# A change to a kernel

A Trainium2 kernel in raw Bass. Each change is traced through the code before it is run; then its result is given, and at the end why.

## The inputs

From the reference program:

~~~python
D_MODEL = 1024
BATCH = 1
SEQ = 256
DEPTH = 2
N_MIXERS = 2
N_A = (DEPTH + 1) // 2
N_B = DEPTH // 2
D_FF = 2816
LRU_WIDTH = D_MODEL
LRU_HEADS = 16
LRU_HEAD_DIM = LRU_WIDTH // LRU_HEADS
LRU_C = 8.0
CONV_WIDTH = 4
SG_WIDTH = D_MODEL
SG_HEADS = 8
SG_HEAD_DIM = SG_WIDTH // SG_HEADS
CHUNK = 128
NORM_EPS = 1e-6
N_META = 16
ATT_HEAD_DIM = 64
ATT_HEADS = D_MODEL // ATT_HEAD_DIM
ATT_KV_HEADS = ATT_HEADS // 8
ATT_WIDTH = ATT_HEADS * ATT_HEAD_DIM
ATT_KV_WIDTH = ATT_KV_HEADS * ATT_HEAD_DIM
WINDOW = 128
ATT_BLOCK = 128
ROT_DIM = ATT_HEAD_DIM // 4
ROPE_THETA = 500000.0
M_HEADS = 4
M_V_DIM = D_MODEL // M_HEADS
M_QK_DIM = M_V_DIM // 2
M_WIDTH = M_HEADS * M_V_DIM
M_QK_WIDTH = M_HEADS * M_QK_DIM
CHUNK_2 = 64
CONV_K = 4
MIX_WIDTH = ATT_WIDTH + M_WIDTH
SPLIT_SIZES = (ATT_WIDTH, ATT_KV_WIDTH, ATT_KV_WIDTH, ATT_WIDTH,
               M_QK_WIDTH, M_QK_WIDTH, M_WIDTH, M_HEADS, M_HEADS, M_WIDTH, M_WIDTH)
IN_WIDTH = sum(SPLIT_SIZES)
EPS = 1e-6
def setup_inputs(seed=0):
    out = dict(first_inputs(seed))
    for name, value in second_inputs(seed + 1).items():
        if name != "x":
            out[name + "_2"] = value
    return out
def setup_inputs(seed=0):
    import zlib
    import numpy as np
    out = dict(_drawn_inputs(seed))
    spreads = {}
    factors = {'rec_gate_a_b': 8.0,
     'rec_gate_x_b': 8.0,
     'sg_v_norm': 3.509,
     'norm_g_2': 8.0,
     'attn_q_norm_g_2': 8.0,
     'attn_k_norm_g_2': 8.0,
     'attn_sink_2': 8.0,
     'mlstm_conv_b_2': 46.096,
     'mlstm_b_i_2': 64.0,
     'mlstm_out_norm_g_2': 8.0}
    for name, (base, spread) in spreads.items():
        noise = np.random.default_rng([zlib.crc32(name.encode()), seed]).standard_normal(out[name].shape)
        drawn = base * np.exp(spread * noise) if base else spread * noise
        out[name] = __import__('jax').numpy.asarray(drawn.astype(out[name].dtype))
    for name, factor in factors.items():
        out[name] = (out[name] * factor).astype(out[name].dtype)
    return out
~~~

## The kernel

This version passes the check below. Parts that the changes do not touch are left out, as marked.

~~~python
import numpy as np
import concourse.bass as bass
from concourse import mybir
from contextlib import ExitStack
P = 128
D = 1024
NC8 = D // P
SEQ = 256
META = 16
L = META + SEQ
FF = 2816
NF = FF // P
DEPTH = 2
KU = 4
CU = 256
RING = 4
# ... lines 17 to 78 left out
    for _n, _k in _rows:
        PAR[_n] = (_t, _r, _k)
        _r += _k
def plan():
    units, pairs, phases = [], [], {}
    def phase(name, src, layer, rows, cols):
        ub, pb = len(units), len(pairs)
        for c0 in cols:
            ks = []
            k = 0
            while k < rows:
                n = min(KU, rows - k) if rows - k != 6 else 3
                ks.append((k, n))
                k += n
            pairs.append([(len(units) + j, k0, n) for j, (k0, n) in enumerate(ks)])
            units.extend((src, layer, k0, n, c0) for k0, n in ks)
        phases[name] = (ub, pb, len(cols))
    wide = range(0, D, CU)
    for l in range(DEPTH):
        for f in (1, 2):
            gate_up = [c + s * FF for c in range(0, FF, CU) for s in (0, 1)]
            phase(f"in{l}{f}", f"ffn{f}_w_in", l, NC8, gate_up)
            phase(f"out{l}{f}", f"ffn{f}_w_out", l, NF, wide)
            if f == 1:
                m = ("rec", "sg")[l]
                phase(m + "_b", m + "_w_in", 0, NC8, [D + c for c in wide])
                phase(m + "_a", m + "_w_in", 0, NC8, wide)
                phase(m + "_out", m + "_w_out", 0, NC8, wide)
    for l in range(DEPTH):
        for n, c in (("kv", [C_KV]), ("mif", [C_MIF]), ("aq", [C_AQ + c for c in wide]),
                     ("mqk", [C_MQK + c for c in wide]), ("mv", [C_MV + c for c in wide]),
                     ("mo", [C_MO + c for c in wide]), ("ag", [C_AG + c for c in wide]),
                     ("mg", [C_MG + c for c in wide])):
            phase(f"{n}{l}", "w_in_2", l, NC8, c)
        phase(f"proj{l}", "w_out_2", l, 2 * NC8, wide)
    return units, pairs, phases
UNITS, PAIRS, PHASES = plan()
STREAM = ("kv", "mif", "aq", "mqk", "mv", "mo", "ag", "mg")
STREAM_UNITS = sum(2 * PHASES[n + "0"][2] for n in STREAM)
ITEMS = [(g, hd) for g in range(2) for hd in [None, *range(8 * g, 8 * g + 8)]]
VISITS = {u: [] for u in range(STREAM_UNITS)}
for _c in range(9):
    VISITS[5 if _c == 0 else 7 + 2 * ((_c - 1) // 2)].append(("turn", _c))
VISITS[14].append(("rs", 0))
VISITS[15].append(("rt", 0))
VISITS[16].append(("rt", 1))
VISITS[17].append(("kx", 0))
for _c in range(6):
    VISITS[14 + 2 * (_c // 2)].append(("silu", _c))
DOUBLE = (22, 26, 30, 32)
for _v, _u in enumerate(sorted([*range(18, 35), *DOUBLE])):
    VISITS[_u].append(("att", _v))
assert _v == len(ITEMS) + 2
VISITS[24].append(("silu", 6))
VISITS[25].append(("silu", 7))
for _c in range(8):
    VISITS[23 + _c].append(("mvt", _c))
for _h in range(M_H):
    for _s, _at in enumerate((34, 36, 37, 39)):
# ... lines 138 to 143 stand in the diff
                attn_q_norm_g_2, attn_k_norm_g_2, attn_sink_2, mlstm_conv_w_2, mlstm_conv_b_2, mlstm_b_i_2,
                mlstm_b_f_2, mlstm_out_norm_g_2, w_out_2, out):
    fp32, fp32r = mybir.dt.float32, mybir.dt.float32r
    ALU, ACT = mybir.AluOpType, mybir.ActivationFunctionType
    MUL, ADD, SUB, MAX, MIN = ALU.mult, ALU.add, ALU.subtract, ALU.max, ALU.min
    dram = dict(ffn1_w_in=ffn1_w_in, ffn1_w_out=ffn1_w_out, ffn2_w_in=ffn2_w_in, ffn2_w_out=ffn2_w_out,
                rec_w_in=rec_w_in, rec_w_out=rec_w_out, sg_w_in=sg_w_in, sg_w_out=sg_w_out, w_in_2=w_in_2,
                w_out_2=w_out_2)
    NU = len(UNITS)
    with ExitStack() as ctx:
        def sb(name, shape, dt=fp32):
            return ctx.enter_context(nc.sbuf_tensor(name, shape, dt))
        def sem(name):
            return ctx.enter_context(nc.semaphore(name))
        ctx.enter_context(nc.allow_non_contiguous_dma(reason="gate columns and biases of a few elements"))
        raw = sb("raw", [P, RING, KU, CU])
        w_hi = sb("w_hi", [P, RING, KU, CU], fp32r)
        w_lo = sb("w_lo", [P, RING, KU, CU], fp32r)
        h = sb("h", [P, NC8, L])
        x_hi = sb("x_hi", [P, NC8 * L], fp32r)
        x_lo = sb("x_lo", [P, NC8 * L], fp32r)
        y_hi = sb("y_hi", [P, NF * SEQ], fp32r)
        y_lo = sb("y_lo", [P, NF * SEQ], fp32r)
        con = sb("con", [P, CONST_ALL])
        ones = sb("ones", [P, P])
        par_rows = sb("par_rows", [P, 2, P])
        par = sb("par", [P, 2, P])
        rstd = sb("rstd", [P, L])
        rms = sb("rms", [P, L])
        sumsq = sb("sumsq", [P, L])
        sq = sb("sq", [P, L])
        epsc = sb("epsc", [P, 1])
        root_of_eps = sb("root_of_eps", [P, 1])
        work = sb("work", [P, WORK_SLOTS * L])
        pre = sb("pre", [P, 2, L + 3])
        bank = [ctx.enter_context(nc.psum_tensor(f"bank{i}", [P, 512], fp32)) for i in range(8)]
        def cst(name, rows=P):
            return con[0:rows, CONST_AT[name]:CONST_AT[name] + CONST_W[name]]
        ident, tri = cst("ident"), cst("tri")
        def pcol(name, k, rows=P):
            t, r, _ = PAR[name]
            return par[0:rows, t, r + k:r + k + 1]
        at = [0]
        def region(slots, width=L):
            o = at[0]
            at[0] += slots * width
            assert at[0] <= WORK_SLOTS * L, at[0]
            return work[:, o:o + slots * width].rearrange("p (c n) -> p c n", n=width)
        ffn_t, ffn_s, ffn_r, ffn_h = (region(2, SEQ) for _ in range(4))
        mixer_at = at[0]
        rec_t, rec_s = (work[:, o * SEQ:(o + 4) * SEQ].rearrange("p (c n) -> p c n", n=SEQ) for o in (0, 4))
        rec_y, rec_x, rec_a, rec_g = (region(NC8, SEQ) for _ in range(4))
        rec_p = region(NC8, SEQ + 3)
        blocks_a, blocks_x = region(NC8, P), region(NC8, P)
        decay = region(12, NC8)
        ws_raw, ws_t, bs_all = region(NC8, P), region(NC8, P), region(NC8, P)
        at[0] = mixer_at
        sg_u, sg_v, sg_s = (region(NC8, SEQ) for _ in range(3))
        v_tok = region(2, D)
        sg_r = region(8, 2)
        at[0] = 0
        q = region(NC8)
        qk_at = at[0]
        qk = region(NC8)
        k_att, k_swap, v_att = region(1)[:, 0], region(1)[:, 0], region(1)[:, 0]
        mv = region(NC8)
        mvt = region(3, D)
        prob = region(2, AW)
        score = region(2, MW)
        norm_at = at[0]
        norms = region(4, NT * NR)
        pt = region(2, AW)
        own_at = at[0]
        va_z = region(3, VZ)
        q_tail = region(2, P)
        cos_g = region(2)
        rot_g = region(2, P)
        qsq = score[:, :, 0:L]
        qc, qs = pt[:, :, 0:L], prob[:, :, 0:L]
        r_t = region(1)[:, 0]
        att_s = region(12, 4)
        g_row = region(6)
        g_tok = region(3, 8)
        den_s = region(8, 4)
        s_b = work[:, own_at:own_at + L]
        diag = work[:, own_at + L:own_at + L + 3 * P].rearrange("p (c n) -> p c n", n=P)
        k_up = cos_g
        m_arg, m_pt = score[:, 0, :], score[:, 1, :]
        pt_at = norm_at - MW
        def wide_qk(c, a):
            return work[:, qk_at + c * L + a:qk_at + c * L + a + FULL]
        def wide_pt(at_):
            return work[:, pt_at + at_:pt_at + at_ + FULL]
        n_sq = pt[:, :, 0:L]
        gate_x, gate_t = prob[:, :, 0:L], region(2)
        exp_b, m_b = gate_t[:, 0, :], gate_t[:, 1, :]
        g_x2 = cos_g
        sinks = sb("sinks", [P, DEPTH * ATT_H])
        sink_tail = sb("sink_tail", [P, 2 * DEPTH])
        neg_sinks = sb("neg_sinks", [P, DEPTH * ATT_H])
        neg_tail = sb("neg_tail", [P, 2 * DEPTH])
        gbias = sb("gbias", [4, 2 * DEPTH])
        xrow = work[:, 0:3 * D].rearrange("p (t n) -> p t n", n=D)
        orow = work[:, 0:2 * D].rearrange("p (t n) -> p t n", n=D)
# ... lines 248 to 253 stand in the diff
        act_hi = sem("act_hi")
        act_ready = sem("act_ready")
        act_new = sem("act_new")
        silu_done, gate_scaled = sem("silu_done"), sem("gate_scaled")
        meta_loaded, meta_t, meta_read, padded = (sem(n) for n in ("meta_loaded", "meta_t", "meta_read", "padded"))
        par_loaded, con_loaded, x_loaded, blk_loaded, sg_loaded, first_par = (
            sem(n) for n in ("par_loaded", "con_loaded", "x_loaded", "blk_loaded", "sg_loaded", "first_par"))
        ones_set, zero_set, cleared = sem("ones_set"), sem("zero_set"), sem("cleared")
        par_t, par_ready, xt_done, xt_read = sem("par_t"), sem("par_ready"), sem("xt_done"), sem("xt_read")
        sq_done, last_sq, sum_done, rms_done = sem("sq_done"), sem("last_sq"), sem("sum_done"), sem("rms_done")
        pool_ch, dch, ach = sem("pool_ch"), sem("dch"), sem("ach")
        final_new, fin_sq, fin_sum = sem("final_new"), sem("fin_sq"), sem("fin_sum")
        decay_e, decay_v = sem("decay_e"), sem("decay_v")
        conv_new, gates_mm, gates_sig, gated_in, ax_new, a2_new, mult2, mult_new = (
            sem(n) for n in ("conv_new", "gates_mm", "gates_sig", "gated_in", "ax_new", "a2_new", "mult2", "mult_new"))
        rec_gelu, rec_bx, scanned = sem("rec_gelu"), sem("rec_bx"), sem("scanned")
        sg_gelu, sg_sqs, sg_sum, sg_rms = sem("sg_gelu"), sem("sg_sqs"), sem("sg_sum"), sem("sg_rms")
        ws_tr, ws_read, vt_tr, vt_read, sg_mm, sg_read = (
            sem(n) for n in ("ws_tr", "ws_read", "vt_tr", "vt_read", "sg_mm", "sg_read"))
        cos_ready, qsq_new, qc_new, turn_mm, q_ready = (
            sem(n) for n in ("cos_ready", "qsq_new", "qc_new", "turn_mm", "q_ready"))
        rs_new, rt_mm, rt_read, k_ready, tail_new = (
            sem(n) for n in ("rs_new", "rt_mm", "rt_read", "k_ready", "tail_new"))
        kx_mm, kx_read, k_swapped = sem("kx_mm"), sem("kx_read"), sem("k_swapped")
        s_mm, s_max, s_exp, s_rec, s_prob0, s_prob = (
            sem(n) for n in ("s_mm", "s_max", "s_exp", "s_rec", "s_prob0", "s_prob"))
        s_tr, s_pt, s_pv, s_out = sem("s_tr"), sem("s_pt"), sem("s_pv"), sem("s_out")
        g_nx, g_e, g_cm, g_exp = sem("g_nx"), sem("g_e"), sem("g_cm"), sem("g_exp")
        tap0, conv2_new, qk_tanh, qk_new, mt_tr, mt_read = (
            sem(n) for n in ("tap0", "conv2_new", "qk_tanh", "qk_new", "mt_tr", "mt_read"))
        m_bc, m_qk, m_arg_new, m_exp_new, m_pt_new = (
            sem(n) for n in ("m_bc", "m_qk", "m_arg_new", "m_exp_new", "m_pt_new"))
        m_num, m_sq, m_den, m_ms, ms_read = sem("m_num"), sem("m_sq"), sem("m_den"), sem("m_ms"), sem("ms_read")
        m_diag, m_bb, m_sb, m_hm = sem("m_diag"), sem("m_bb"), sem("m_sb"), sem("m_hm")
        gate_act, ot_tr, stored = sem("gate_act"), sem("ot_tr"), sem("stored")
        ot_read = [sem(f"ot_read{g}") for g in range(4)]
        block = ctx.enter_context(nc.Block())
        def xview(t, k, n):
            return t[:, k * n:(k + 1) * n]
        SPLITS = {}
        cnt = 0
        for name, k in [("x_in01", 8), ("y_out01", NF), ("x_rec_b", 8), ("y_rec_out", 8), ("x_in02", 8), ("y_out02", NF),
                        ("x_in11", 8), ("y_out11", NF), ("x_sg_b", 8), ("y_sg_out", 8), ("x_in12", 8), ("y_out12", NF),
                        ("x_kv0", 8), ("y_proj0", 16), ("x_kv1", 8), ("y_proj1", 16)]:
            SPLITS[name] = cnt
            cnt += k
        def units_of(pair):
            return PAIRS[pair]
        SG_LOADS = 16 * (3 + 16 * DEPTH + 3)
        @block.sync
        def _(sp):
            sp.dma_start(con[:, 0:P], consts[:, 0:P]).then_inc(con_loaded, 16)
            t, r, k = PAR["ffn1_norm"]
            sp.dma_start(par_rows[r:r + k, t, :], ffn1_norm.rearrange("l (c p) -> (l c) p", p=P)).then_inc(first_par, 16)
            sp.dma_start(xrow[0:META, 2, :], meta_2).then_inc(meta_loaded, 16)
            for t in range(2):
                sp.dma_start(xrow[:, t, :], x[0, t * P:(t + 1) * P, :]).then_inc(x_loaded, 16)
            rows = dict(ffn1_norm=ffn1_norm, ffn2_norm=ffn2_norm, mix_norm=mix_norm,
# ... lines 312 to 328 left out
            def load(U, src, wait):
                n = UNITS[U][3]
                if wait is not None:
                    sp.wait_ge(lo_made, wait)
                sp.dma_start(raw[:, U % RING, 0:n, :], src).then_inc(w_loaded[U % RING], 16)
# ... lines 334 to 348 left out
            def straight(name, first=0):
                ub, pb, npairs = PHASES[name]
                for pr in range(pb + first, pb + npairs):
                    for U, _, n in PAIRS[pr]:
                        src, l, k0, n, c0 = UNITS[U]
# ... lines 354 to 357 left out
                        if name.startswith("mif"):
                            sp.wait_ge(lo_made, U - RING + 1)
                            for g in range(2):
                                sp.dma_start(raw[:, U % RING, 0:n, 32 * g:32 * g + 4],
                                             a[k0 * P:(k0 + n) * P, c0 + 4 * g:c0 + 4 * g + 4].rearrange(
                                                 "(k p) n -> p k n", p=P)).then_inc(w_loaded[U % RING], 16)
                            continue
                        load(U, a[k0 * P:(k0 + n) * P, c0:c0 + CU].rearrange("(k p) n -> p k n", p=P),
                             U - RING + 1 if U >= RING else None)
            def gate_up(name):
                ub, pb, _ = PHASES[name]
                src, l, _, _, _ = UNITS[ub]
                cols = dram[src][l].rearrange("(s k p) (f j n) -> s f j p k n", k=KU, p=P, f=2, n=CU)
                first = 1 if ub == 0 else 0
                def turn(i):
                    for j in range(4):
                        U = ub + j
                        wait = U - RING + 1 + 4 * i
                        load(U, cols[j % 2, j // 2, i], None if isinstance(i, int) and wait <= 0 else wait)
# ... lines 377 to 388 left out
            for n in ("rec_b", "rec_a", "rec_out"):
# ... lines 390 to 407 left out
        MIF_UNITS = {U for l in range(DEPTH) for U, _, _ in PAIRS[PHASES[f"mif{l}"][1]]}
        LANDED = {}
        _c = [0] * RING
        for U in range(NU):
            _c[U % RING] += 32 if U in MIF_UNITS else 16
            LANDED[U] = _c[U % RING]
        LOOPED = {name: PHASES[name] for name in ("in01", "in02", "in11", "in12")}
        @block.tensor
        def _(pe):
            mm = nc.tensor.matmul
            def unit(U, k0, n, pair, npair_off, xs, N, first, last, ready, off, tiles=2, wide_x=False,
                     mid=None):
                hi, lo = xs
                pe.wait_ge(lo_made, U + 1 + off)
                s = U % RING
                for m in range(tiles):
                    T = 2 * pair + m
                    acc = bank[T % 4][:, 0:N]
                    if first and not (isinstance(off, int) and T - 3 + off // 2 <= 0):
                        pe.wait_ge(tile_read, T - 3 + tile_off(off))
                    for j in range(n):
# ... lines 429 to 431 left out
                        wh, wl = (t[:, s, j, m * P:(m + 1) * P] for t in (w_hi, w_lo))
# ... lines 433 to 444 left out
            def tile_off(off):
                return off // 2 if isinstance(off, int) else off_half[0]
# ... lines 447 to 459 left out
            def in_phase(name, n, ready):
                ub, pb, _ = PHASES[name]
# ... lines 462 to 472 left out
            def out_phase(name, ready, N=SEQ, after=None):
                ub, pb, npairs = PHASES[name]
# ... lines 475 to 512 left out
            pb = PHASES["rec_b"][1]
            for p in range(8):
                def after(j, r0=2 * p):
# ... lines 516 to 520 left out
                    if r0 + j in GATES_AT:
                        gate_products(GATES_AT.index(r0 + j))
# ... lines 523 to 528 left out
            ub, pb, _ = PHASES["sg_b"]
# ... lines 530 to 537 left out
            ub, pb, _ = PHASES["sg_a"]
# ... lines 539 to 582 left out
            for l in range(DEPTH):
# ... lines 584 to 680 left out
                def mvt_chunk(c):
                    n = NC8 * l + c
                    pe.wait_ge(tile_read, 2 * PHASES[f"mv{l}"][1] + c + 1)
# ... lines 684 to 759 left out
                for ph in STREAM:
                    pb = PHASES[f"{ph}{l}"][1]
                    narrow = l == DEPTH - 1 and ph in ("aq", "mo", "ag", "mg")
                    for p in range(PHASES[f"{ph}{l}"][2]):
                        pair(pb + p, xs, SEQ if narrow else L, ready=SPLITS[f"x_kv{l}"] if ph == "kv" else None,
                             after=visits, tiles=1 if ph == "mif" else 2, wide_x=narrow, mid=mid)
                pb = PHASES[f"proj{l}"][1]
# ... lines 767 to 776 left out
        def _(act):
            activation = nc.scalar.activation
            chain = [0]
            def split_w(U, off=0):
                if U >= NU:
                    return
                n, s = UNITS[U][3], U % RING
                act.wait_ge(w_loaded[s], LANDED[U] + (off * 4 if not isinstance(off, int) else 4 * off))
                if not (isinstance(off, int) and U - RING + 1 + off <= 0):
                    act.wait_ge(unit_done, U - RING + 1 + off)
                nc.scalar.copy(w_hi[:, s, 0:n, :], raw[:, s, 0:n, :]).then_inc(hi_made, 1)
# ... lines 788 to 793 left out
            def ahead(pr):
                for U, _, _ in units_of(pr):
                    split_w(U + LEAD)
# ... lines 797 to 804 left out
            def gate_turn(pb, ub, i, first=None):
                o4, o = 4 * i, (4 * i if not isinstance(i, int) else 4 * i)
                for U in (ub, ub + 1):
                    split_w(U + LEAD, o)
# ... lines 809 to 813 left out
                for U in (ub + 2, ub + 3):
                    split_w(U + LEAD, o)
                for m in range(2):
                    act.wait_ge(tile_read, 2 * pb + 2 + m + 1 + o4)
                    if isinstance(i, int):
# ... lines 819 to 823 left out
            def in_phase(name, n):
                ub, pb, _ = PHASES[name]
# ... lines 826 to 828 left out
            def out_phase(name, g, N=SEQ, T0=META, before=None, sq=True):
                ub, pb, npairs = PHASES[name]
                for p in range(npairs):
                    for U, _, _ in units_of(pb + p):
                        split_w(U + LEAD)
# ... lines 834 to 844 left out
            for c in range(NC8):
                act.wait_ge(xt_read, c + 1)
                split_x(x_hi, c, SEQ, h[:, c, META:L], pcol("ffn1_norm", c))
                if c == 2:
                    split_w(0)
            split_w(1)
            last_square(h[:, NC8 - 1, META:L], META)
            split_w(2)
            in_phase("in01", 0)
            act.wait_ge(decay_v, 1)
            activation(decay[:, 1, :], decay[:, 0, :], ACT.Exp).then_inc(decay_e, 1)
            out_phase("out01", lambda c: pcol("mix_norm", c))
            pb = PHASES["rec_b"][1]
# ... lines 858 to 863 left out
            def decays(cs):
# ... lines 865 to 868 left out
                for c in cs:
                    activation(rec_t[:, c % 4, :], rec_a[:, c, :], ACT.Tanh, scale=decay[:, 3, c:c + 1]).then_inc(ach, 1)
                chain[0] += len(cs)
                act.wait_ge(ach, chain[0])
                for c in cs:
                    activation(rec_a[:, c, :], rec_a[:, c, :], ACT.Exp, scale=decay[:, 2, c:c + 1]).then_inc(ax_new, 1)
# ... lines 875 to 887 left out
            for p in range(8):
                for U, _, _ in units_of(pb + p):
                    if r == 13:
                        gelu(0, 4)
                    split_w(U + LEAD)
# ... lines 893 to 915 left out
            _, pb, _ = PHASES["sg_b"]
# ... lines 917 to 924 left out
            _, pb, _ = PHASES["sg_a"]
# ... lines 926 to 949 left out
            for l in range(DEPTH):
                I0 = len(ITEMS) * l
                T0 = META if l == DEPTH - 1 else 0
                def turn(c):
                    n = 9 * l + c
                    src = k_att if c == 0 else q[:, c - 1, :]
                    act.wait_ge(tile_read, 2 * PHASES[f"kv{l}"][1] + 1 if c == 0 else 2 * PHASES[f"aq{l}"][1] + c)
# ... lines 957 to 1051 left out
                for ph in STREAM:
                    pb = PHASES[f"{ph}{l}"][1]
                    for p in range(PHASES[f"{ph}{l}"][2]):
                        for j, (U, _, _) in enumerate(units_of(pb + p)):
                            split_w(U + LEAD)
# ... lines 1057 to 1080 left out
                                if ph == "mo":
                                    for m in range(2):
                                        act.wait_ge(tile_read, T + m + 1)
                                        activation(mv[:, 2 * p + m, T0:L], mv[:, 2 * p + m, T0:L], ACT.Tanh,
                                                   scale=0.5).then_inc(gate_act, 1)
                                if ph in ("ag", "mg"):
                                    for m in range(2):
                                        act.wait_ge(tile_read, T + m + 1)
                                        activation(gate_t[:, m, T0:L], gate_x[:, m, T0:L], ACT.Tanh,
                                                   scale=0.5).then_inc(gate_act, 1)
                                    later = (ph, p)
                            for kind, n in [s for s in steps if s[0] != "turn"] + \
                                    [s for s in VISITS[min(u + 1, STREAM_UNITS - 1)] if s[0] == "turn"]:
                                do[kind](n)
                            u += 1
                out_phase(f"proj{l}", (lambda c: pcol("norm_g_2", NC8 + c)) if l == 0 else None, N=L, T0=0,
                          before=lambda: gate_chunks(*later), sq=l == 0)
            for g in range(2):
                act.wait_ge(ot_tr, g + 1)
                nc.scalar.copy(orow[:, g, 0:4 * P], bank[4 + g][:, :]).then_inc(ot_read[g], 1)
        @block.gpsimd
        def _(pool):
            nc.gpsimd.memset(ones[:, :], 1.0)
            nc.gpsimd.memset(epsc[:, :], EPS).then_inc(ones_set, 1)
            TT = nc.gpsimd.tensor_tensor
            chain = [0]
            def link(i_):
                chain[0] += 1
                i_.then_inc(pool_ch, 1)
                pool.wait_ge(pool_ch, chain[0])
            def squares(src, wait, T0, done, chunks=NC8 - 1):
                for c in range(chunks):
                    wait(c)
                    if c == 0:
                        link(TT(sumsq[:, T0:L], src(c), src(c), MUL))
                    else:
                        link(TT(sq[:, T0:L], src(c), src(c), MUL))
                        i_ = TT(sumsq[:, T0:L], sumsq[:, T0:L], sq[:, T0:L], ADD)
                        if c < chunks - 1:
                            link(i_)
                        else:
                            i_.then_inc(done, 1)
            def h_squares(n, name, T0):
                pb = PHASES[name][1]
                if n:
                    pool.wait_ge(sum_done, n + (n == 7))
                squares(lambda c: h[:, c, T0:L], lambda c: pool.wait_ge(tile_read, 2 * pb + c + 1), T0, sq_done)
            def gate_scale(f):
                def turn(i):
                    for m in range(2):
                        pool.wait_ge(silu_done, 22 * f + m + 1 + 2 * i)
                        TT(ffn_r[:, m, :], ffn_s[:, m, :], rstd[:, META:L], MUL).then_inc(gate_scaled, 1)
                with pool.Fori(0, FF // CU) as i:
                    turn(i)
            squares(lambda c: h[:, c, META:L], lambda c: pool.wait_ge(xt_read, c + 1), META, sq_done)
            nc.gpsimd.memset(blocks_a[:, :, :], 0.0)
            nc.gpsimd.memset(blocks_x[:, :, :], 0.0)
            nc.gpsimd.memset(pre[:, :, 0:3], 0.0)
# ... lines 1139 to 1144 stand in the diff
                    TT(rec_x[:, c, :], rec_x[:, c, :], rec_g[:, c, :], MUL).then_inc(gated_in, 1)
                if b:
                    pool.wait_ge(mult2, 4)
# ... lines 1148 to 1153 stand in the diff
            gate_scale(2)
            h_squares(4, "out11", META)
            pool.wait_ge(sum_done, 5)
            squares(lambda c: sg_v[:, c, :], lambda c: pool.wait_ge(sg_gelu, c + 1), META, sg_sqs, NC8)
            pool.wait_ge(sg_sum, 1)
            h_squares(5, "sg_out", META)
            pool.wait_ge(tile_read, 2 * PHASES["in12"][1])
            nc.gpsimd.memset(norms[:, :, :], 1.0)
            nc.gpsimd.memset(den_s[:, :, :], 1.0)
            nc.gpsimd.memset(g_tok[:, :, :], 0.0)
            nc.gpsimd.memset(att_s[:, :, :], 0.0)
            nc.gpsimd.memset(q_tail[:, :, :], 0.0)
            nc.gpsimd.memset(k_swap, 0.0)
            nc.gpsimd.memset(r_t, 0.0)
            nc.gpsimd.memset(g_row[:, 4, :], 0.0)
            nc.gpsimd.memset(pt[:, :, :], 0.0)
            nc.gpsimd.memset(m_pt[:, MOFF[2]:MW], 0.0)
            nc.gpsimd.memset(mvt[:, 2, :], 0.0).then_inc(padded, 1)
            pool.wait_ge(sg_loaded, SG_LOADS)
            nc.gpsimd.tensor_scalar(neg_sinks[:, :], sinks[:, :], -1.0, None, MUL)
            nc.gpsimd.tensor_scalar(neg_tail[:, :], sink_tail[:, :], -1.0, None, MUL).then_inc(cleared, 1)
            gate_scale(3)
            h_squares(6, "out12", META)
            pool.wait_ge(fin_sq, 2)
            pool.wait_ge(sum_done, 7)
            link(TT(sumsq[:, 0:L], mv[:, 0, :], mv[:, 1, :], ADD))
            for c in range(2, NC8):
                pool.wait_ge(fin_sq, c + 1)
                i_ = TT(sumsq[:, 0:L], sumsq[:, 0:L], mv[:, c, :], ADD)
                if c < NC8 - 1:
                    link(i_)
            i_.then_inc(fin_sum, 1)
            for l in range(DEPTH):
                I0 = len(ITEMS) * l
                def att(v):
                    if 1 <= v <= len(ITEMS):
                        g, hd = ITEMS[v - 1]
                        n = I0 + v - 1
                        i = (v - 1) % 2
                        pr, rec = prob[:, i, :], att_s[:, 8 + i, :]
                        TS = nc.gpsimd.tensor_scalar
                        pool.wait_ge(s_rec, n + 1)
                        if hd is None:
                            TS(pr[:, P:L], pr[:, P:L], rec[:, 0:1], None, MUL).then_inc(s_prob, 1)
                        else:
                            TS(pr[:, P:AW], pr[:, P:AW], rec[:, 1:2], None, MUL).then_inc(s_prob, 1)
                def turn(c):
                    n = 9 * l + c
                    src = k_att if c == 0 else q[:, c - 1, :]
                    pool.wait_ge(tile_read, 2 * PHASES[f"kv{l}"][1] + 1 if c == 0 else 2 * PHASES[f"aq{l}"][1] + c)
                    if c == 0:
                        pool.wait_ge(cos_ready, l + 1)
                        if l:
                            pool.wait_ge(m_hm, M_H * l)
                    if n >= 2:
                        pool.wait_ge(q_ready, n - 1)
                    TT(qs[:, n % 2, :], src, cst("sin"), MUL)
                    TT(qc[:, n % 2, :], src, cos_g[:, 0 if c else 1, :], MUL).then_inc(qc_new, 1)
                    if c == NC8:
                        nc.gpsimd.memset(va_z[:, :, :], 0.0)
                        pool.wait_ge(qc_new, n + 1)
                        nc.gpsimd.memset(k_up[:, :, :], 0.0).then_inc(padded, 1)
                def silu(c):
                    pool.wait_ge(qk_tanh, NC8 * l + c + 1)
                    link(TT(gate_t[:, c % 2, :], gate_t[:, c % 2, :], qk[:, c, :], MUL))
                    TT(qk[:, c, :], qk[:, c, :], gate_t[:, c % 2, :], ADD).then_inc(qk_new, 1)
                for u in range(STREAM_UNITS):
                    for kind, n in VISITS[u]:
                        if kind in ("att", "turn", "silu"):
                            dict(att=att, turn=turn, silu=silu)[kind](n)
                if l == 0:
                    h_squares(7, "proj0", 0)
        @block.vector
        def _(dve):
            V = nc.vector
            TT, TS, STT = V.tensor_tensor, V.tensor_scalar, V.scalar_tensor_tensor
            chain = [0]
            def link(i_):
                chain[0] += 1
                i_.then_inc(dch, 1)
                dve.wait_ge(dch, chain[0])
# ... lines 1235 to 1240 stand in the diff
            def ahead(pr):
                for U, _, _ in units_of(pr):
                    split_w(U + LEAD)
            def split_x(dst_lo, dst_hi, k, N, src, count, scale=None):
                dve.wait_ge(act_hi, count + 1)
                hi = xview(dst_hi, k, N).bitcast(fp32)
                if scale is None:
                    i_ = TT(xview(dst_lo, k, N), src, hi, SUB)
                else:
                    i_ = STT(out=xview(dst_lo, k, N), in0=src, scalar=scale, in1=hi, op0=MUL, op1=SUB)
                i_.then_inc(act_ready, 1)
            def inverse(n, T0):
                dve.wait_ge(rms_done, n + 1)
                link(V.reciprocal(rstd[:, T0:L], rms[:, T0:L]))
            def wait_tile(pr, m, off=0):
                if m == 0 and len(units_of(pr)) and pr not in ONE_TILE:
                    dve.wait_ge(first_done, FIRSTS[pr] + 1 + (off // 2 if isinstance(off, int) else 2 * off_i[0]))
                else:
                    dve.wait_ge(unit_done, units_of(pr)[-1][0] + 1 + off)
            off_i = [0]
            ONE_TILE = {PHASES[f"mif{l}"][1] for l in range(DEPTH)}
            FIRSTS = {}
            k_ = 0
            for pr_ in range(len(PAIRS)):
                FIRSTS[pr_] = k_
                k_ += pr_ not in ONE_TILE
            def tile(pr, m, N):
                return bank[(2 * pr + m) % 4][:, 0:N]
            def scaled(pr, m, dst, N, T0, off=0):
                wait_tile(pr, m, off)
                TT(dst, tile(pr, m, N), rstd[:, T0:L], MUL).then_inc(tile_read, 1)
            def gate_turn(pb, ub, i, f, count, first=None):
                o = 4 * i
                off_i[0] = i
                for U in (ub, ub + 1):
                    split_w(U + LEAD, o)
                if first is not None:
                    inverse(first, META)
                for m in range(2):
                    scaled(pb, m, ffn_t[:, m, :], SEQ, META, o)
                for U in (ub + 2, ub + 3):
                    split_w(U + LEAD, o)
                for m in range(2):
                    wait_tile(pb + 1, m, o)
                    dve.wait_ge(gate_scaled, 22 * f + m + 1 + 2 * i)
                    TT(ffn_h[:, m, :], tile(pb + 1, m, SEQ), ffn_r[:, m, :], MUL).then_inc(tile_read, 1)
                for m in range(2):
                    dve.wait_ge(act_hi, count + m + 1 + 2 * i)
                    if isinstance(i, int):
                        lo, hi = (xview(t, 2 * i + m, SEQ) for t in (y_lo, y_hi))
                    else:
                        lo, hi = (t[:, bass.ds(i * (2 * SEQ) + m * SEQ, SEQ)] for t in (y_lo, y_hi))
                    TT(lo, ffn_h[:, m, :], hi.bitcast(fp32), SUB).then_inc(act_ready, 1)
            def in_phase(name, f, n, count):
                ub, pb, _ = PHASES[name]
                gate_turn(pb, ub, 0, f, count, first=n)
                if name == "in01":
                    parameters()
                with dve.Fori(1, FF // CU) as i:
                    gate_turn(pb, ub, i, f, count)
            def out_phase(name, g, count, half=0.5, N=SEQ, T0=META, before=None):
                ub, pb, npairs = PHASES[name]
                for p in range(npairs):
                    for U, _, _ in units_of(pb + p):
                        split_w(U + LEAD)
# ... lines 1306 to 1316 left out
            V.tensor_copy(par[:, 0, 0:16], bank[0][:, 0:16]).then_inc(par_ready, 1)
            dve.wait_ge(par_ready, 1)
            dve.wait_ge(meta_t, 1)
            V.tensor_copy(h[:, :, 0:META], bank[1][:, 0:NC8 * META].rearrange("p (c n) -> p c n", n=META)).then_inc(meta_read, 1)
            for c in range(NC8 + 1):
                if c < NC8:
                    dve.wait_ge(xt_done, c + 1)
                    V.tensor_copy(h[:, c, META:L], bank[4 + c % 4][:, 0:SEQ]).then_inc(xt_read, 1)
# ... lines 1325 to 1327 left out
                if c == 3:
                    split_w(0)
            split_w(1)
            split_w(2)
            def parameters():
                rows1 = sum(k for (t, _, k) in PAR.values() if t == 1)
                dve.wait_ge(par_t, 2)
                V.tensor_copy(par[:, 0, 16:P], bank[5][:, 16:P])
                V.tensor_copy(par[:, 1, 0:rows1], bank[5][:, P:P + rows1]).then_inc(par_ready, 1)
# ... lines 1337 to 1339 left out
            def log1p(dst, e, t0, t1, t2, part=None):
                if part in (None, 0):
                    link(TS(t0, e, 2.0, None, ADD))
                    link(V.reciprocal(t1, t0))
                    link(TT(t0, e, t1, MUL))
                    link(TT(t1, t0, t0, MUL))
# ... lines 1346 to 1352 left out
            link(STT(out=decay[:, 0, :], in0=lam, scalar=-1.0, in1=lam, op0=MUL, op1=MIN))
            V.tensor_copy(decay[:, 11, :], decay[:, 0, :]).then_inc(decay_v, 1)
            dve.wait_ge(decay_e, 1)
            log1p(decay[:, 4, :], decay[:, 1, :], decay[:, 5, :], decay[:, 6, :], decay[:, 7, :])
            link(TS(decay[:, 8, :], lam, -1.0, 0.0, MUL, MAX))
            link(TT(decay[:, 9, :], decay[:, 8, :], decay[:, 4, :], ADD))
            TS(decay[:, 2, :], decay[:, 9, :], -8.0, None, MUL)
            TS(decay[:, 3, :], decay[:, 9, :], 8.0, None, MUL).then_inc(decay_v, 1)
            out_phase("out01", lambda c: pcol("mix_norm", c), SPLITS["x_rec_b"])
            pb = PHASES["rec_b"][1]
# ... lines 1363 to 1380 left out
            def scans(cs):
                for c in cs:
                    dve.wait_ge(mult_new, c // 4 + 1)
                    dve.wait_ge(gated_in, c + 1)
                    TT(rec_x[:, c, :], rec_x[:, c, :], rec_p[:, c, 0:SEQ], MUL).then_inc(rec_bx, 1)
                for c in cs:
                    dve.wait_ge(rec_bx, c + 1)
                    V.tensor_tensor_scan(rec_g[:, c, :], rec_a[:, c, :], rec_x[:, c, :], 0.0, MUL, ADD).then_inc(scanned, 1)
            def outputs(cs):
                for c in cs:
                    dve.wait_ge(scanned, c + 1)
                    dve.wait_ge(rec_gelu, c + 1)
                    TT(rec_y[:, c, :], rec_y[:, c, :], rec_g[:, c, :], MUL).then_inc(act_new, 1)
# ... lines 1394 to 1397 left out
            for p in range(8):
                for j, (U, _, _) in enumerate(units_of(pb + p)):
# ... lines 1400 to 1407 left out
                    split_w(U + LEAD)
# ... lines 1409 to 1433 left out
            _, pb, _ = PHASES["sg_b"]
            for p in range(4):
# ... lines 1436 to 1440 left out
                if p == 1:
                    dve.wait_ge(ws_tr, 1)
                    for c in range(NC8):
                        i_ = TT(ws_t[:, c, :], bank[5 + c // 4][:, (c % 4) * P:(c % 4 + 1) * P], tri, MUL)
                        if c % 4 == 3:
                            i_.then_inc(ws_read, 1)
            _, pb, _ = PHASES["sg_a"]
# ... lines 1448 to 1451 left out
            link(V.reciprocal(sg_r[:, 1, :], sg_r[:, 0, :]))
# ... lines 1453 to 1465 left out
            def outputs2(cs):
                for c in cs:
                    dve.wait_ge(sg_gelu, NC8 + c + 1)
                    TT(sg_s[:, c, :], sg_s[:, c, :], sg_u[:, c, :], MUL).then_inc(act_new, 1)
# ... lines 1470 to 1492 left out
            def rsqrt(y, x, t):
# ... lines 1494 to 1496 left out
                for _ in range(3):
                    link(TT(t, y, y, MUL))
                    link(STT(out=t, in0=t, scalar=-0.5, in1=x, op0=MUL, op1=MUL))
                    link(STT(out=y, in0=t, scalar=1.5, in1=y, op0=ADD, op1=MUL))
            for l in range(DEPTH):
# ... lines 1502 to 1513 left out
                def gates_in(pr):
# ... lines 1515 to 1518 left out
                    TT(g_row[0:4, 3, :], b0[0:4, 0:L], rstd[0:4, :], MUL)
                    link(TT(g_row[0:4, 0, :], b0[32:36, 0:L], rstd[32:36, :], MUL))
                    TS(g_row[0:4, 3, :], g_row[0:4, 3, :], gbias[:, l:l + 1], None, ADD)
                    link(TS(g_row[0:4, 0, :], g_row[0:4, 0, :], gbias[:, DEPTH + l:DEPTH + l + 1], None, ADD))
                    V.tensor_copy(g_row[0:1, 4, 0:1], g_row[0:1, 0, 0:1]).then_inc(tile_read, 2)
                    STT(out=g_row[0:4, 1, :], in0=g_row[0:4, 0, :], scalar=-1.0, in1=g_row[0:4, 0, :], op0=MUL,
                        op1=MIN).then_inc(g_nx, 1)
                def forget_rows(part):
# ... lines 1527 to 1531 left out
                    link(STT(out=g_row[0:4, 1, :], in0=g_row[0:4, 0, :], scalar=0.0, in1=g_row[0:4, 5, :], op0=MIN, op1=SUB))
                    link(V.memset(g_row[0:4, 0, :], 1.0))
                    link(V.tensor_tensor_scan(g_row[0:4, 2, :], g_row[0:4, 0, :], g_row[0:4, 1, :], 0.0, MUL, ADD))
                    link(TT(g_row[0:4, 3, :], g_row[0:4, 3, :], g_row[0:4, 2, :], SUB))
                    link(V.tensor_tensor_scan(g_row[0:4, 4, :], g_row[0:4, 3, :], g_row[0:4, 3, :], 0.0, MAX, MAX))
                    link(TT(g_row[0:4, 5, :], g_row[0:4, 2, :], g_row[0:4, 4, :], ADD))
# ... lines 1538 to 1545 left out
                def turn(c):
# ... lines 1547 to 1549 left out
                    TT(dst, bank[5 + n % 2][:, 0:L], qc[:, n % 2, :], ADD).then_inc(q_ready, 1)
                def rt():
                    dve.wait_ge(rt_mm, 2 * l + 2)
                    TT(k_att, k_att, bank[6][:, 0:L], MUL).then_inc(k_ready, 1)
                    for g in range(2):
                        for e in range(2):
                            i_ = TT(q_tail[g * DH:(g + 1) * DH, g, e * DH:(e + 1) * DH].rearrange("p (c t) -> p c t", t=TAIL),
# ... lines 1557 to 1560 left out
                def kx():
                    dve.wait_ge(kx_mm, l + 1)
                    dve.wait_ge(padded, l + 2)
                    V.tensor_copy(k_up[0:DH, 0, :], k_att[0:DH, :])
                    for t, (a, b) in enumerate(LT):
                        i_ = V.tensor_copy(va_z[0:b - a, t, DH:VZ].rearrange("p (g n) -> p g n", n=P)[:, :, 0:DH],
                                           bank[5][0:b - a, t * P:(t + 1) * P].rearrange("p (g n) -> p g n", n=DH))
                    link(i_)
                    V.memset(k_att[0:DH, :], 0.0)
                    V.tensor_copy(g_tok[:, 0:2, :], bank[5][:, 3 * P:3 * P + 16].rearrange("p (t n) -> p t n", n=8))
                    V.tensor_copy(g_tok[0:TAIL, 2, :], bank[5][0:TAIL, 3 * P + 16:3 * P + 24]).then_inc(kx_read, 1)
                def att(v):
                    if v < len(ITEMS):
# ... lines 1574 to 1580 left out
                        if hd is None:
                            link(V.tensor_tensor_reduce(s[:, 0:L], bank[4][:, 0:L], cst("tmask"), 1.0, NEG, ADD, MAX, mx[:, 0:1]))
                            TS(nm[:, 0:1], mx[:, 0:1], -1.0, neg_tail[:, 2 * l + g:2 * l + g + 1], MUL, MIN).then_inc(s_max, 1)
                        else:
                            am = cst("amask")
                            V.tensor_tensor_reduce(s[:, 0:P], bank[4][:, 0:P], am[:, 0:P], 1.0, NEG, ADD, MAX, mx[:, 0:1])
                            link(V.tensor_tensor_reduce(s[:, P:AW], bank[4][:, P:AW], am[:, P:AW], 1.0, NEG, ADD, MAX,
# ... lines 1588 to 1593 left out
                    if v >= 3:
                        g, hd = ITEMS[v - 3]
                        n = I0 + v - 3
                        if hd is None:
                            dve.wait_ge(s_pv, n + 1)
                            V.tensor_copy(q[:, 4 * g:4 * g + 4, 2 * P:L],
                                          bank[7][:, 0:DH].rearrange("p (c t) -> p c t", t=TAIL)).then_inc(s_out, 1)
                        elif hd % 2:
                            dve.wait_ge(s_pv, n + 1)
                            V.tensor_copy(q[:, hd // 2, 0:2 * P], bank[7][:, 0:2 * P]).then_inc(s_out, 1)
                def att_later(v):
                    if v < len(ITEMS):
                        i = v % 2
                        dve.wait_ge(s_exp, I0 + v + 1)
                        link(TT(att_s[:, 10 + i, 0:2], att_s[:, 3 * i + 2, 0:2], att_s[:, 6 + i, 0:2], ADD))
                        V.reciprocal(att_s[:, 8 + i, 0:2], att_s[:, 10 + i, 0:2]).then_inc(s_rec, 1)
# ... lines 1610 to 1624 left out
                def ml(hd, stage):
                    n = M_H * l + hd
                    if stage == 0:
# ... lines 1628 to 1630 left out
                        for t, (a, b) in enumerate(LT):
                            i_ = TT(m_arg[0:b - a, MOFF[t]:MOFF[t] + b - a], bank[4][0:b - a, a:b],
                                    con[0:b - a, CONST_AT["mmask"]:CONST_AT["mmask"] + b - a], ADD)
                        i_.then_inc(m_arg_new, 1)
                def ml_later(hd, stage):
# ... lines 1636 to 1647 left out
                    if stage == 1:
# ... lines 1649 to 1652 left out
                        for r, c in small:
                            i_ = TT(den_s[r, 0, c], bank[4][r, 400 + c.start:400 + c.stop], den_s[r, 0, c], MAX)
                        i_.then_inc(m_den, 1)
                        dve.wait_ge(m_den, n + 1)
                        link(TT(den_s[:, 0, 0:3], den_s[:, 0, 0:3], g_tok[:, :, 4 + hd], MAX))
# ... lines 1658 to 1687 left out
                def gated(ph, p):
# ... lines 1689 to 1694 left out
                    for m in range(2):
# ... lines 1696 to 1701 left out
                        else:
                            if m == 0:
                                dve.wait_ge(m_hm, M_H * l + p + 1)
                            i_ = TT(mv[:, c, T0:L], mv[:, c, T0:L], gate_x[:, m, T0:L], MUL)
                        i_.then_inc(act_new, 1)
                def gated_lo(ph, p):
                    for m in range(2):
# ... lines 1709 to 1713 left out
                        TT(y_lo[:, cols], src[:, c, T0:L], y_hi[:, cols].bitcast(fp32), SUB).then_inc(act_ready, 1)
# ... lines 1715 to 1745 left out
                def attention_unit(U, ph, p, j, pr, steps):
# ... lines 1747 to 1749 left out
                    for kind, n in steps:
                        do[kind](n)
                        if not split:
                            split_w(U + LEAD)
# ... lines 1754 to 1761 left out
                for ph in STREAM:
                    pb = PHASES[f"{ph}{l}"][1]
                    for p in range(PHASES[f"{ph}{l}"][2]):
                        pr = pb + p
                        for j, (U, _, _) in enumerate(units_of(pr)):
# ... lines 1767 to 1781 left out
                            split_w(U + LEAD)
# ... lines 1783 to 1806 left out
            for g in (2, 3):
                c0, n, _ = OUT_GROUPS[g]
                dve.wait_ge(ot_tr, g + 1)
                V.tensor_copy(orow[:, :, c0 * P:(c0 + n) * P],
# ... lines 1811 to 1832 left out
~~~

## The check

Each version is built for the chip and then run in the instruction-level simulator with its race detector on. The run must end, and the outputs must be finite and agree with the reference within bounds. A version can fail by a data race, a semaphore race, a deadlock, NaN or inf, wrong values, a read of memory that it has not written, or a refusal by the build. The simulator fills memory that was never written with NaN and refuses most reads of bytes that still belong to an earlier tile.

## Change 1, to the kernel above

~~~diff
--- before.py
+++ after.py
@@ -138,6 +138,7 @@
         VISITS[4 * _h + _at].append(("ml", (_h, _s)))
 OUT_GROUPS = [(0, 4, [0]), (0, 4, [1]), (4, 2, [0, 1]), (6, 2, [0, 1])]
 GATES_AT = (3, 5, 7, 8)
+POOL_LO = [PAIRS[PHASES["rec_b"][1]][0][0] + r for r in (10, 14, 16, 18)]
 def build_stack(nc: bass.Bass, consts, x, ffn1_norm, ffn1_w_in, ffn1_w_out, mix_norm, ffn2_norm, ffn2_w_in, ffn2_w_out,
                 rec_w_in, rec_conv_w, rec_conv_b, rec_gate_a_w, rec_gate_a_b, rec_gate_x_w, rec_gate_x_b, rec_lambda,
                 rec_w_out, sg_w_in, sg_v_norm, sg_w_s, sg_b_s, sg_w_out, final_norm, meta_2, norm_g_2, w_in_2,
@@ -248,6 +249,7 @@
         w_loaded = [sem(f"w_loaded{i}") for i in range(RING)]
         hi_made = sem("hi_made")
         lo_made = sem("lo_made")
+        pool_lo = sem("pool_lo")
         unit_done = sem("unit_done")
         first_done = sem("first_done")
         tile_read = sem("tile_read")
@@ -1139,6 +1141,10 @@
             nc.gpsimd.memset(rec_p[:, :, 0:3], 0.0).then_inc(zero_set, 1)
             gate_scale(0)
             h_squares(1, "out01", META)
+            def split_w(U):
+                n, s = UNITS[U][3], U % RING
+                pool.wait_ge(hi_made, U + 1)
+                TT(w_lo[:, s, 0:n, :], raw[:, s, 0:n, :], w_hi[:, s, 0:n, :].bitcast(fp32), SUB).then_inc(pool_lo, 1)
             for b in (0, 4):
                 for c in range(b, b + 4):
                     pool.wait_ge(gates_sig, 2 * c + 2)
@@ -1148,6 +1154,8 @@
                 for c in range(b, b + 4):
                     pool.wait_ge(ax_new, c + 1)
                     TT(rec_s[:, c % 4, :], rec_a[:, c, :], rec_a[:, c, :], MUL).then_inc(a2_new, 1)
+                for U in POOL_LO[1:] if b else POOL_LO[:1]:
+                    split_w(U)
             h_squares(2, "rec_out", META)
             gate_scale(1)
             h_squares(3, "out02", META)
@@ -1235,6 +1243,11 @@
             def split_w(U, off=0):
                 if U >= NU:
                     return
+                if isinstance(off, int) and U + off in POOL_LO:
+                    return
+                if isinstance(off, int) and U + off - 1 in POOL_LO:
+                    dve.wait_ge(pool_lo, POOL_LO.index(U + off - 1) + 1)
+                    V.memset(decay[:, 10, 0:1], 0.0).then_inc(lo_made, 1)
                 n, s = UNITS[U][3], U % RING
                 dve.wait_ge(hi_made, U + 1 + off)
                 TT(w_lo[:, s, 0:n, :], raw[:, s, 0:n, :], w_hi[:, s, 0:n, :].bitcast(fp32), SUB).then_inc(lo_made, 1)
~~~

### Trace

1. The hunks in order.
 - `POOL_LO` takes unit numbers at offsets 10, 14, 16, 18 from the first rec_b unit.
 - A new semaphore `pool_lo` is added.
 - Pool gets its own `split_w(U)`, which reads `raw` and `w_hi`, writes `w_lo`, and increments `pool_lo`.
 - Pool calls it for `POOL_LO[:1]` after the b=0 group and for `POOL_LO[1:]` after the b=4 group.
 - DVE `split_w` skips those units. On the following unit it waits for `pool_lo`, runs a memset of `decay[:, 10, 0:1]` that increments `lo_made`, then does its own split.

2. Unit numbers. in01 has 22 column blocks of 2 units, so 44. out01 has 22 rows split as 4,4,4,4,3,3, which is 6 units over 4 pairs, so 24. rec_b starts at 68, rec_a at 76, rec_out at 84, in02 at 92. `POOL_LO` is therefore [78, 82, 84, 86]. The index `[0][0]` picks the unit number from the first triple, and `PHASES` and `PAIRS` exist by then.

3. Does `lo_made` keep one increment per unit? DVE at U=77 brings it to 78. U=78 returns. U=79 waits `pool_lo` ≥ 1, the memset gives 79, and its TT gives 80. U=82 returns, and U=83 waits for 2 and gives 83 and 84. U=84 is skipped, since the `POOL_LO` test comes first. U=85 waits for 3 and gives 85 and 86. U=87 waits for 4 and gives 87 and 88. All later counts match the passing version.

4. Can a looped call meet these numbers wrongly? `gate_turn` with i=0 gives an int offset of 0, with U near 0 or from 92 plus the lead. Inside `Fori` the offset is a register expression and `isinstance(off, int)` is false. The in01 loop ends before unit 78 and in02 begins after 87, so none is skipped there. The calls `split_w(0)`, `split_w(1)` and `split_w(2)` before the first phase fit a lead of 3.

5. Is the slot safe for Pool's write? Unit 78 is slot 2, last used by unit 74. Pool waits `hi_made` ≥ 79. ACT made that copy after `act.wait_ge(unit_done, U - RING + 1 + off)`, which is 75, so PE had finished unit 74 and its reads of `w_lo`. PE in turn had waited for DVE's write of unit 74. The same copy waited `w_loaded`, so `raw` has landed. The arithmetic repeats for 82, 84 and 86.

6. Can the next load overwrite `raw` under Pool? Unit 82 loads after `lo_made` ≥ 79. That value comes only from the memset, which follows DVE's wait on `pool_lo` ≥ 1, attached to Pool's completed TT. PE's `pe.wait_ge(lo_made, U + 1 + off)` for unit 78 is 79, so it too is behind Pool's write. Every increment of `lo_made` still comes from the DVE queue, and only Pool increments `pool_lo`. Neither semaphore is cleared.

7. Is the memset target free? `decay` has 12 rows, and the printed code uses 0 to 9 and 11. From `mixer_at`, 8192 columns of rec buffers, 2072 of `rec_p` and 2048 of blocks precede it, so it starts at +12312. The gated sg arrays take 6144+2048+16 columns and stay below it. The `ws_raw` region comes after it. Nothing printed reads row 10. Successive memsets write the same value from one strict FIFO queue, with waits and other DVE instructions between them.

8. Are the operands legal for Pool? All three are in SBUF, with at most [128, 4, 256] elements. The subtraction has the same dtypes as DVE's, and `w_lo` is a float32r tensor in both. The Trainium skill's page "GPSIMD Engine Reference" lists `tensor_tensor` on that engine and bars PSUM. Each core works on its own partitions, and the two inputs come from ACT behind a semaphore, so no Pool-to-Pool read arises.

9. Can the engines wait in a ring at unit 78? DVE reaches the split of 79 in its turn r=8. Pool must first have `gates_sig` ≥ 8 and `ax_new` ≥ 4. PE stops no earlier than r=10 for lack of `lo_made` 79. The gate products of chunks 0 to 3 are issued at r=3 and r=5, before that stop. ACT can make the high part of unit 81, which needs `unit_done` 78 (units 0 to 77), so it can run to that copy in its r=10 turn. If its first `decays` stand no later than there and need no DVE work after r=8, Pool proceeds. Their place is in lines left out.

10. The same at unit 82. DVE waits at r=12 for `pool_lo` 2. Pool needs `gates_sig` 16, `mult2` 4 and `ax_new` 8. The last gate products are at r=8. PE can run to r=13, and ACT to its r=14 turn, since the copy of 85 needs `unit_done` 82. The printed `if r == 13: gelu(0, 4)` shows a turn where ACT moves to the gelu work, which suggests decays and multipliers stand before it. Whether they do is again in omitted lines. If `mult2` came from DVE after r=12, a ring would close, but no printed line places it there.

11. Units 84 and 86. With 82 released, Pool next waits `hi_made` 85. The copy of unit 84 needs `unit_done` 81, available without 82. The copy of 86 needs `unit_done` 83, so unit 82 done, and that is released by DVE at U=83. DVE waits for 86 only at the split of 87, in the turn of unit 84. PE gets 84 from DVE's U=85 turn at r=14. Pool has no other waits between these splits, so they advance in order.

12. Does delaying Pool upset `h_squares(2, "rec_out")`? It follows 86 and waits `sum_done` 2 and tile reads of rec_out, which begin with unit 84 onwards. Those tiles do not precede the split of 87 in any way that 86 needs. This holds.

13. Weighing. Ordering, counts, slots and values close. The riskiest access is Pool's write of `w_lo` for unit 78, closed by `pool.wait_ge(hi_made, U + 1)` before and `dve.wait_ge(pool_lo, ...)` after. The remaining risk is a deadlock at r=8 or r=12, resting on unseen positions of ACT and DVE work. The printed lines close no such ring, so the forecast is a pass.

Verdict before the run: it passes the check (chance of passing: 69 in 100).

### Result

The version passed the check. It also gave the right result on a Trainium2 chip.

## Why change 1 passed

A near version failed with a semaphore race:

~~~text
SemaphoreRace: DVE (I-13422) increments semaphore 105:lo_made from 82 to 83 and is not ordered after SP (I-241)'s wait for it >= 81, which can be met by DVE (I-13398) (incremented it to 81) and also by this update: on hardware the wait may pass after either.
~~~

From that version to this one:

~~~diff
--- before.py
+++ after.py
@@ -1248,5 +1248,5 @@
                 if isinstance(off, int) and U + off - 1 in POOL_LO:
                     dve.wait_ge(pool_lo, POOL_LO.index(U + off - 1) + 1)
-                    dve.sem_inc(lo_made, 1)
+                    V.memset(decay[:, 10, 0:1], 0.0).then_inc(lo_made, 1)
                 n, s = UNITS[U][3], U % RING
                 dve.wait_ge(hi_made, U + 1 + off)
~~~

The place most easily broken is the stand-in increment of `lo_made` for a unit that Pool splits. `V.memset(decay[:, 10, 0:1], 0.0).then_inc(lo_made, 1)` keeps it right. It is a VectorE instruction, so its increment comes on completion, behind the DVE splits queued before it. `dve.wait_ge(pool_lo, ...)` ahead of it puts Pool's finished write of `w_lo` first.

The near version had `dve.sem_inc(lo_made, 1)` there. Its message names the increment from 82 to 83, which is the stand-in for unit 82, and SP's wait for 81, which is `U - RING + 1` for the load of unit 84. That wait should mean that unit 80 is split. A bare increment belongs to the sequencer and can land while the split TTs of units 80 and 81 are still running; the `pool_lo` wait orders it after Pool's work, not after DVE's own. The wait for 81 could then pass early and let the load overwrite slot 0 of `raw` under the split of unit 80 (likely; not run).

The rule that decides is the Trainium skill's PSUM page: a sequencer instruction waits only for dispatch, and an increment attached to the engine instruction fires on completion. The message agrees. The version also gave the right result on the chip.

The trace in hindsight. The forecast was right. One clause is false: step 8 says that Pool's two inputs come from ACT, but only `w_hi` does; `raw` is loaded by SP's DMA, and its landing is covered through ACT's wait on `w_loaded`, as step 5 says. The conclusion of step 8 stands. Steps 3, 5 and 6 hold: one increment of `lo_made` per unit, Pool's write behind `hi_made`, and both the reload of `raw` and PE behind the stand-in increment.

The trace did not ask why that increment hangs on a memset. Step 6 only noted that every increment "comes from the DVE queue", which would be equally true of the near version that raced; step 7 touched FIFO order only for the memsets' own bytes.

Steps 9 and 10 rested on left-out lines: the places of `decays` and `mult2`, the chunks per gate product, and a lead of 3 taken from the first splits. The recounted values 79, 83, 85 and 87 do not depend on the lead and so do not test it. The pass settles the doubt about a ring of waits.

To carry over. When the work that a semaphore counts is split between two engines and one engine forwards the count for the other, check that the forwarded increment is attached to an engine instruction queued behind the earlier counted work, or is otherwise ordered after that work's increments or after each wait that does not count it, because a bare sequencer increment can land before that work completes.
